# A change to a kernel

A Trainium2 kernel in Tile. Each change is traced through the code before it is run; then its result is given, and at the end why.

## The inputs

From the reference program:

~~~python
D_MODEL = 1024
BATCH = 1
SEQ = 256
DEPTH = 2
MIX_W = D_MODEL // 4
N_BRANCH = 4
CHUNK = 64
EPS = 1e-6
ROPE_BASE = 10000.0
CONV_K = 4
RET_HEADS = 4
RET_DK = MIX_W // RET_HEADS
RET_DV = MIX_W // RET_HEADS
SSD_HEADS = 4
SSD_P = MIX_W // SSD_HEADS
SSD_N = 128
SSD_GROUPS = 2
SSD_CONV_CH = MIX_W + 2 * SSD_GROUPS * SSD_N
GLA_HEADS = 4
GLA_DK = MIX_W // (2 * GLA_HEADS)
GLA_DV = MIX_W // GLA_HEADS
GLA_RANK = 16
GLA_TAU = 16.0
ML_HEADS = 4
ML_DK = MIX_W // ML_HEADS
ML_DV = MIX_W // ML_HEADS
D_FF = 2816
N_EXPERTS = 8
TOP_K = 2
EXPERT_FF = 2816
IN_SIZES = (
    MIX_W, MIX_W, MIX_W, MIX_W,
    MIX_W, SSD_CONV_CH, SSD_HEADS,
    GLA_HEADS * GLA_DK, GLA_HEADS * GLA_DK, MIX_W, MIX_W, GLA_RANK,
    2 * MIX_W, MIX_W, MIX_W, ML_HEADS, ML_HEADS,
    N_BRANCH * D_MODEL,
)
IN_COLS = sum(IN_SIZES)
kernel_name = 'hybrid_parallel_mixers_moe'
~~~

The reference program's inputs, by name, type and shape:

~~~text
x: float32 [1, 256, 1024]
mix_norm_g: float32 [2, 1024]
w_in: float32 [2, 1024, 7964]
ret_norm_g: float32 [2, 256]
ssd_conv_w: float32 [2, 4, 768]
ssd_conv_b: float32 [2, 768]
ssd_dt_bias: float32 [2, 4]
ssd_a_log: float32 [2, 4]
ssd_d: float32 [2, 4]
ssd_norm_g: float32 [2, 256]
gla_w_alpha: float32 [2, 16, 128]
gla_b_alpha: float32 [2, 128]
gla_norm_g: float32 [2, 256]
ml_conv_w: float32 [2, 4, 512]
ml_conv_b: float32 [2, 512]
ml_b_i: float32 [2, 4]
ml_b_f: float32 [2, 4]
ml_norm_g: float32 [2, 256]
w_branch: float32 [2, 4, 256, 1024]
w_out: float32 [2, 1024, 1024]
ffn_norm_g: float32 [2, 1024]
ffn_w1: float32 [1, 1024, 2816]
ffn_w3: float32 [1, 1024, 2816]
ffn_w2: float32 [1, 2816, 1024]
router_w: float32 [1, 1024, 8]
moe_w1: float32 [1, 8, 1024, 2816]
moe_w3: float32 [1, 8, 1024, 2816]
moe_w2: float32 [1, 8, 2816, 1024]
final_norm_g: float32 [1024]
~~~

## The kernel

This version passes the check below. Parts that the changes do not touch are left out, as marked.

~~~python
from collections import deque
from contextlib import ExitStack
import numpy as np
import concourse.bass as bass
import concourse.tile as tile
from concourse import mybir
from concourse._compat import with_exitstack
F32 = mybir.dt.float32
F32R = mybir.dt.float32r
I32 = mybir.dt.int32
BF16 = mybir.dt.bfloat16
U32 = mybir.dt.uint32
AF = mybir.ActivationFunctionType
OP = mybir.AluOpType
AX = mybir.AxisListType
PSUM = bass.MemoryType.PSUM
P = 128
D = 1024
S = 256
L = 2
KT = D // P
MW = 256
FF = 2816
NE = 8
EPS = 1e-6
BIG = 1e30
C_RQ, C_RK, C_RV, C_RG = 0, 256, 512, 768
# ... lines 28 to 38 stand in the diff
    f32 = np.float32
    half = 32
    inv = (10000.0 ** (-np.arange(half, dtype=np.float64) / half)).astype(f32)
    ang = np.arange(S, dtype=f32)[:, None] * inv[None, :]
    cos = np.cos(ang.astype(np.float64)).T
    sin = np.sin(ang.astype(np.float64)).T
    cols = {}
    cols["ident"] = np.eye(P)
# ... lines 47 to 56 left out
    cols["ones"] = np.ones((P, P))
    m = np.where(j > i, BIG, 0.0)
    cols["posmask"] = np.concatenate([m, np.zeros((P, P)), m], 1)
    cols["iota"] = np.tile(np.arange(P)[None, :], (P, 1))
# ... lines 61 to 73 left out
    order = ("ident", "iota", "tris", "ones", "tri", "hmask", "posmask", "gmask", "cos", "sin", "perm", "decay")
    offs, at = {}, 0
    for k in order:
        v = cols[k]
        offs[k] = (at, v.shape[1])
        at += v.shape[1]
# ... lines 80 to 82 left out
def _bcast(ap, dims):
    return bass.AP(tensor=ap.tensor, offset=ap.offset, ap=[[0, P]] + dims)
WARM = 10
ORDERED = {mybir.EngineType.DVE, mybir.EngineType.Activation}
class Load:
    def __init__(self, src, shape, use, axis=0, extra=None):
# ... lines 89 to 97 stand in the diff
    def step(self, now):
        try:
            n = next(self.gen)
            self.due = now + (1500 * n if n else 700)
        except StopIteration:
            self.done = True
class Trunk:
    def __init__(self, ctx, tc, a, out):
# ... lines 106 to 118 stand in the diff
        self.mixc = mixc
        self.mixk = mixc.tile([P, C_ARRAY.shape[1] - C_KEEP], F32, name="mixk")
        self.free, self.debt = deque("A"), 0
        self.n, self.now, self.active = 0, 0, []
    def num(self):
        self.n += 1
        return self.n
    def psum(self, shape=(P, 512)):
        return self.ps.tile(list(shape), F32, tag="ps", name=f"ps{self.num()}")
    def c(self, name):
        o, n = C_OFFS[name]
        return self.keep[:, o:o + n] if o < C_KEEP else self.mixk[:, o - C_KEEP:o - C_KEEP + n]
    def block(self, name, dt=F32):
        return self.wst.tile([P, 2048], dt, tag="blk", bufs=BLOCKS, name=f"{name}{self.num()}")
    def chunks(self, n, kind="A"):
        if n > 0:
            self.free.extend(kind * n)
        for _ in range(-n):
            if self.free:
                self.free.pop()
            else:
# ... lines 140 to 151 stand in the diff
                self.debt -= 1
            else:
                self.free.append(ld.kind)
        def prepare(n):
            fetch()
            while len(cut) < min(n, len(halves)):
                ld, i = halves[len(cut)]
                cut.append(self.cut(ld, i))
                if i == 1:
                    back(ld)
                fetch()
        at = 0
        self.prepare = lambda n: prepare(at + n)
        for e in plan:
            if isinstance(e, Side):
                self.spawn(e)
            elif isinstance(e, Load):
                for i in range(2):
                    prepare(at + AHEAD + 1)
                    e.use(i, *cut[at])
                    cut[at] = None
# ... lines 173 to 181 stand in the diff
            else:
                e()
        while self.active:
            self.tick(True)
    def spawn(self, sd):
        self.active.append(sd)
        sd.step(self.now)
    def tick(self, force=False):
        for sd in list(self.active):
            if not sd.done and (force or sd.due <= self.now):
                sd.step(self.now)
        self.active = [sd for sd in self.active if not sd.done]
    def finish(self, sd):
        for _ in range(1000):
            if sd.done:
                return
# ... lines 198 to 209 stand in the diff
        a, b = ld.shape
        if ld.axis == 0:
            a //= 2
            src = ld.raw[:, i * a:(i + 1) * a]
        else:
            b //= 2
            src = ld.raw[:, :, i * b:(i + 1) * b]
        more = 28 if ld.extra is not None else 0
        w = b + more
        parts = []
        for k in ("hi", "lo"):
            t = self.parts.tile([P, HALF], F32R, tag=k, bufs=SPL, name=f"{k}{self.num()}")
            parts.append(t[:, :a * w].rearrange("p (a b) -> p a b", a=a))
        hi, lo = parts
        nc = self.nc
        self.split(hi[:, :, :b], lo[:, :, :b], src)
        if more:
            self.split(hi[:, :, b:], lo[:, :, b:], self.narrow[ld.extra][:, i * a:(i + 1) * a])
        return hi, lo
    def split(self, hi, lo, src):
# ... lines 230 to 239 left out
    def tiles(self, outs, stats, movs, start, stop):
        for g, (a, b) in enumerate(zip(stats, movs)):
            gs = slice(SUB * g, SUB * g + SUB)
            ins = self.nc.tensor.matmul(outs[gs], a, b, start=start, stop=stop, tile_position=(0, SUB * g))
            self.tc.keep_in_program_order(ins)
        self.now += max(200, movs[0].free_size() * 1.676)
        self.tick()
    def warm(self, n):
        nc = self.nc
        pt = self.psum()
        for _ in range(n):
# ... lines 251 to 270 left out
    def load_gain(self, name, l, queue=None):
        src = self.a[name]
        if len(src.shape) == 2:
            src = src[l]
# ... lines 275 to 277 left out
    def load_tables(self):
# ... lines 279 to 282 left out
        rows = self.mixc.tile([102, P], F32, name="rows")
# ... lines 284 to 294 left out
        self.rows = rows
# ... lines 296 to 300 left out
    def load_narrow(self, l):
        raw = self.mixc.tile([P, KT, 28], F32, tag="narrow", bufs=1, name=f"narrow{l}")
# ... lines 303 to 311 left out
        pt = self.psum()
        nc.tensor.transpose(pt[:, :102], self.rows, self.c("ident")[:102, :102])
# ... lines 314 to 321 left out
        self.nc.scalar.activation(self.hg, self.hg, AF.Copy, scale=0.25)
    def rsqrt(self, out, ss, n):
        nc = self.nc
        sh = list(ss.shape)
# ... lines 326 to 340 left out
    def norm(self, gain, h=None):
        nc = self.nc
        n = self.num()
        if h is None:
            h = self.block("h").rearrange("p (a d) -> p a d", a=2)
        for t in range(2):
            s = self.act.tile([P, 1], F32, tag="s", bufs=2, name=f"s{t}_{n}")
            r = self.act.tile([P, 1], F32, tag="rstd", bufs=2, name=f"rstd{t}_{n}")
            nc.vector.tensor_add(s, self.ss[:, t, 0:1], self.ss[:, t, 1:2])
            self.rsqrt(r, s, D)
            for u in range(2):
                us = slice(u * 512, (u + 1) * 512)
                nc.vector.scalar_tensor_tensor(h[:, t, us], self.x[:, t, us], r, gain[:, us], op0=OP.mult, op1=OP.mult)
        return h
# ... lines 355 to 361 left out
                    self.nc.tensor.transpose(pt[:, k], h[:, t, (q + k) * P:(q + k + 1) * P], self.c("ident"))
# ... lines 363 to 368 left out
    def w_cols(self, w, c0, n, k0=0, k1=KT):
        return w.rearrange("(k p) c -> p k c", p=P)[:, k0:k1, c0:c0 + n]
    def proj_cm(self, w, c0, hT, done):
        st = {}
        def use(u, wh, wl):
            if u == 0:
                st["pt"] = self.psum((P, 2, S))
            hi, lo = hT()
            for k in range(KT):
                self.mm3(st["pt"][:, u], wh[:, k], wl[:, k], hi[:, k], lo[:, k], k == 0, k == KT - 1)
            if u == 1:
                done(st.pop("pt"))
        return [Load(self.w_cols(w, c0, 256), (KT, 256), use, axis=1)]
    def proj_tm(self, w, c0, hT, done):
        st = {}
        def use(k0, i, wh, wl):
            if k0 + i == 0:
                st["pt"] = [self.psum(), self.psum()]
            hi, lo = hT()
            for t in range(2):
                sl = slice(t * P, (t + 1) * P)
                for k in range(2):
                    kk = k0 + 2 * i + k
                    self.mm3(st["pt"][t], hi[:, kk, sl], lo[:, kk, sl], wh[:, k], wl[:, k], kk == 0, kk == KT - 1)
            if k0 + 2 * i == KT - 2:
                done(st.pop("pt"))
# ... lines 395 to 397 left out
        self.nc.tensor.transpose(out, col.to_broadcast([P, P]), self.c("ident"))
    def rows_of(self, col, hh):
        pt = self.psum()
# ... lines 401 to 403 left out
    def decays(self, rows, cols):
        nc = self.nc
        d = self.mo.tile([P, 384], F32, tag="dec", bufs=2, name=f"dec_{self.num()}")
        pm = self.c("posmask")
        nc.vector.scalar_tensor_tensor(d[:, :256], rows, cols[0], pm[:, :256], op0=OP.subtract, op1=OP.add)
        nc.vector.scalar_tensor_tensor(d[:, 256:], rows[:, P:], cols[1], pm[:, 256:], op0=OP.subtract, op1=OP.add)
        nc.scalar.activation(d, d, AF.Exp, scale=-1.0)
# ... lines 411 to 413 left out
        pt = self.psum()
# ... lines 415 to 424 left out
    def head_norm(self, y, o, gs, scale=None):
# ... lines 426 to 433 left out
        nc.vector.tensor_reduce(ss, sq, axis=AX.X, op=OP.add)
# ... lines 435 to 465 left out
    def mixers(self, l):
        nc, a, tc = self.nc, self.a, self.tc
        w = a["w_in"][l]
        ident = self.c("ident")
        G = {}
        plan = []
        add = plan.append
        T = lambda shape, name, bufs=1, dt=F32, tag=None: G["mp"].tile(
            list(shape), dt, tag=tag or name, bufs=bufs, name=f"{name}{l}")
        gs_tile = lambda name: T((P, 2, MW), name, 2, tag="gs")
# ... lines 476 to 490 left out
            G["mp"] = G["si"].enter_context(tc.tile_pool(name=f"mix{l}", bufs=1))
# ... lines 492 to 640 left out
            def go():
                yield 1
                G["gqk"] = gqk = T((P, 2, S), "gqk")
                nc.scalar.activation(gqk[:, 0], pt[:, 0], AF.Copy, scale=32.0 ** -0.5)
                nc.vector.tensor_copy(gqk[:, 1], pt[:, 1])
            add_side("gqk", go())
        def gla_scores():
            yield from wait("gqk")
# ... lines 649 to 664 left out
            yield from wait("gv")
# ... lines 666 to 738 left out
                    G["gs" + name] = gs = gs_tile("gs" + name)
# ... lines 740 to 759 left out
                def go():
                    if b0 == 0:
                        G["mqk"] = cm_tile("mqk", 4)
                    yield 1
                    yield from self.conv(pt, b0, 60 + l * 16, 92 + l * 4, 4, G["mqk"])
                add_side(f"mqk{b0}", go())
            return done
        def mlstm():
            for n in ("narrow", "mqk0", "mqk2"):
                yield from wait(n)
            cc, mcol, em, mqk = G["cc"], G["mcol"], G["em"], G["mqk"]
            yield from wait("mv")
# ... lines 772 to 775 left out
            for hh in range(4):
                rows = self.rows_of(mcol, hh)
                r0 = 64 * (hh % 2)
                sc = self.scores(mqk[r0:r0 + 64, 2 + hh // 2], mqk[r0:r0 + 64, hh // 2])
# ... lines 780 to 800 left out
        def ssd_conv(b0):
            def done(pt):
                def go():
                    if b0 == 0:
                        G["xbc"] = cm_tile("xbc", 6)
                    yield 1
                    yield from self.conv(pt, b0, l * 24, 48 + l * 6, 6, G["xbc"])
                add_side(f"xbc{b0}", go())
            return done
        def ssd():
            for n in ("narrow", "xbc0"):
                yield from wait(n)
# ... lines 813 to 823 left out
            for n in ("xbc2", "xbc4"):
                yield from wait(n)
            o, late = out_tile(), None
            for g in range(2):
                sc = self.scores(xbc[:, 2 + g], xbc[:, 4 + g])
                for hh in (2 * g, 2 * g + 1):
                    rows = self.rows_of(cum, hh)
# ... lines 831 to 857 left out
        def rotary(b):
            def done(pt):
                def go():
# ... lines 861 to 878 left out
        def retention():
            for n in ("rqk0", "rqk2"):
                yield from wait(n)
            rr, dec = G["rr"], self.c("decay")
            yield from wait("rv")
            o, late = out_tile(), None
            for hh in range(4):
                r0 = 64 * (hh % 2)
                sc = self.scores(rr[r0:r0 + 64, 2 + hh // 2], rr[r0:r0 + 64, hh // 2])
# ... lines 888 to 901 left out
        def need(*names):
            def go():
                for n in names:
                    self.finish(sides[n])
            add(go)
        gates = {}
        def gate(n, kb):
            def done(pt):
                def go():
                    yield 1
                    gates[n, kb] = g = self.mo.tile([P, 2, S], F32, tag="gate", bufs=GATES, name=f"gate{l}_{n}_{kb}")
                    nc.scalar.activation(g, pt, AF.Tanh, scale=0.5)
# ... lines 914 to 918 left out
        def branch(kb):
            def use(q, wh, wl):
# ... lines 921 to 924 left out
                yh, yl = G["yh"], G["yl"]
# ... lines 926 to 933 left out
                def go():
                    m = G["me"].tile([P, 4, S], F32, tag="m", bufs=2, name=f"m{l}_{kb}_{q}")
                    yield 1
                    for n2 in range(2):
                        for n in (2 * n2, 2 * n2 + 1):
                            nc.vector.scalar_tensor_tensor(m[:, n], gates[n, kb][:, q], 1.0, pts[n2][:, n % 2],
                                                           op0=OP.add, op1=OP.mult)
                    nc.gpsimd.tensor_tensor(m[:, 0:2], m[:, 0:2], m[:, 2:4], op=OP.add)
                    nc.gpsimd.tensor_tensor(m[:, 0], m[:, 0], m[:, 1], op=OP.add)
                    yield 1
                    self.split(G["mh"][:, kb + q], G["ml"][:, kb + q], m[:, 0])
# ... lines 945 to 972 left out
        for b in (0, 2):
            plan += self.proj_cm(w, C_MQK + b * P, hT, ml_conv(b))
# ... lines 975 to 977 left out
        plan += self.proj_tm(w, C_MV, hT, values("m", 3, "ml"))
        plan += self.proj_cm(w, C_GQ, hT, gla_qk)
        plan += self.proj_tm(w, C_GV, hT, values("g", 2, "silu"))
        need("ssd")
        for b in (0, 2):
            plan += self.proj_cm(w, C_RQ + b * P, hT, rotary(b))
        spawn("ret", retention)
        plan += self.proj_tm(w, C_RV, hT, values("r", 0, "silu"))
        plan += gate_loads(0)
        add(to_merge)
        add(branch(0))
# ... lines 989 to 996 stand in the diff
            add(lambda: self.chunks(-1))
        add(end)
        return plan
    def residual_loads(self, aT, w, before):
        wv = w.rearrange("(k p) d -> p k d", p=P)
        st = {}
        def use(c, k0, i, wh, wl):
            if c == 0:
                before(k0 + 2 * i)
            if k0 + i == 0:
                st[c] = [self.psum() for _ in range(2)]
            ah, al = aT()
            for t in range(2):
                sl = slice(t * P, (t + 1) * P)
                for k in range(2):
                    kk = k0 + 2 * i + k
                    self.mm3(st[c][t], ah[:, kk, sl], al[:, kk, sl], wh[:, k], wl[:, k], kk == 0, kk == KT - 1)
            if k0 + 2 * i == KT - 2:
                def go():
                    if c == 0:
                        yield 1
                    for t in range(2):
                        self.add_x(t, c, st[c][t])
# ... lines 1020 to 1022 left out
    def ffn(self, l):
        nc, a, tc = self.nc, self.a, self.tc
        w1, w3, w2 = a["ffn_w1"][l // 2], a["ffn_w3"][l // 2], a["ffn_w2"][l // 2]
        w2v = w2.rearrange("(f p) d -> p f d", p=P)
        NF = FF // 256
        G, plan, gch = {}, [], {}
        hT = lambda: G["hT"]
        def begin():
            G["so"] = ExitStack()
            G["fp"] = G["so"].enter_context(tc.tile_pool(name=f"ffn{l}", bufs=2))
# ... lines 1033 to 1036 left out
        def up(f):
            got = []
            def done(pt):
# ... lines 1040 to 1042 left out
                def go():
                    yield 1
                    tiles = [G["fp"].tile([P, 2, S], dt, tag=n, name=f"{n}{l}_{f}")
                             for n, dt in (("g", F32), ("gh", F32R), ("gl", F32R))]
                    g, gh, gl = tiles
                    nc.scalar.activation(g, got[0], AF.Silu)
                    nc.vector.tensor_mul(g, g, got[1])
                    yield 0
                    self.split(gh, gl, g)
                    G[f] = gh, gl
# ... lines 1053 to 1055 left out
        def down(f):
            def use(u, wh, wl):
                self.finish(gch[f])
                if f == 0 and u == 0:
                    G["acc"] = [[self.psum() for _ in range(2)] for _ in range(2)]
                gh, gl = G[f]
                for t in range(2):
                    sl = slice(t * P, (t + 1) * P)
                    for c in range(2):
                        cs = slice(c * 512, (c + 1) * 512)
                        self.mm3(G["acc"][t][c], gh[:, u, sl], gl[:, u, sl], wh[:, 0, cs], wl[:, 0, cs],
                                 f == 0 and u == 0, f == NF - 1 and u == 1)
            return Load(w2v[:, 2 * f:2 * f + 2], (2, D), use)
# ... lines 1069 to 1073 left out
        plan.append(begin)
        for f in range(NF):
            plan += up(f)
            if f:
                plan.append(down(f - 1))
        plan.append(down(NF - 1))
        plan.append(end)
        return plan
    def route(self, l):
        nc, a = self.nc, self.a
        ident = self.c("ident")
# ... lines 1085 to 1091 stand in the diff
        self.turned(h, lambda q, t, pt: nc.scalar.activation(hT[:, q, t], pt, AF.Copy))
        self.rows_in_parts(h)
        nc.scalar.dma_start(self.kept.rearrange("p (a d) -> p a d", a=2), h)
        pl = self.psum()
        lg = T((P, 2, NE), "lg")
        for t in range(2):
            for k in range(KT):
                nc.tensor.matmul(pl[:, t * NE:(t + 1) * NE], hT[:, k, t * P:(t + 1) * P], self.rw[:, k],
                                 start=k == 0, stop=k == KT - 1)
        nc.vector.tensor_copy(lg, pl[:, :2 * NE].rearrange("p (t e) -> p t e", t=2))
        self.warm(6)
        iota = self.c("iota")
        io = iota[:, None, :NE].to_broadcast([P, 2, NE])
        io8 = T((P, 2, NE), "io8")
        nc.vector.tensor_scalar(io8, io, -float(NE), None, op0=OP.add)
        tb = lambda ap: ap[:, :, None].to_broadcast([P, 2, NE])
        tops, ohs = [], []
        cur = lg
        for r in range(2):
            m, i_ = T((P, 2), f"m{r}"), T((P, 2), f"i{r}")
            c, oh = T((P, 2, NE), f"c{r}"), T((P, 2, NE), f"oh{r}")
            nc.vector.tensor_reduce(m, cur, axis=AX.X, op=OP.max)
            nc.vector.tensor_tensor(c, cur, tb(m), op=OP.is_equal)
            nc.vector.tensor_mul(c, c, io8)
            nc.vector.tensor_reduce(i_, c, axis=AX.X, op=OP.min)
            nc.vector.tensor_tensor(oh, io8, tb(i_), op=OP.is_equal)
            if r == 0:
                cur = T((P, 2, NE), "lg2")
                nc.vector.scalar_tensor_tensor(cur, oh, -3e38, lg, op0=OP.mult, op1=OP.add)
            tops.append(m)
            ohs.append(oh)
        sel_ = T((P, 2, NE), "sel", F32R)
        sel = sel_.bitcast(F32)
        nc.vector.tensor_add(sel_, ohs[0], ohs[1])
        pk = self.psum()
        tris, ones = self.ranks[:, :P], self.ranks[:, P:]
        pv = [pk[:, i * NE:(i + 1) * NE] for i in range(3)]
        nc.tensor.matmul(pv[0], tris, sel_[:, 0], start=True, stop=True)
        nc.tensor.matmul(pv[1], ones, sel_[:, 0], start=True, stop=False)
        nc.tensor.matmul(pv[1], tris, sel_[:, 1], start=False, stop=True)
        self.slot = slot = T((P, 2, NE), "slot")
# ... lines 1133 to 1145 stand in the diff
            nc.scalar.activation(e2, e2, AF.Exp)
            pool.tensor_scalar(gw[:, 0], e2, 1.0, None, op0=OP.add)
            nc.vector.reciprocal(gw[:, 0], gw[:, 0])
            pool.tensor_tensor(gw[:, 1], gw[:, 0], e2, op=OP.mult)
            self.gate = gate = T((P, 2, NE), "gate")
            for r in range(2):
                pool.tensor_tensor(ohs[r], ohs[r], tb(gw[:, r]), op=OP.mult)
# ... lines 1153 to 1305 stand in the diff
                    nc.vector.tensor_add(xs, pt, xs)
                    if last:
                        self.squares(t, c)
        def go(name, s, gen):
            st[name, s] = sd = Side(gen)
            self.spawn(sd)
# ... lines 1312 to 1351 stand in the diff
                us = slice(u * 512, (u + 1) * 512)
                queue.dma_start(ov[:, t, us], y[:, t, us])
@with_exitstack
def trunk(ctx, tc, a, out):
    t = Trunk(ctx, tc, a, out)
    plan = [t.load_x, "fetch", lambda: t.load_narrow(0), lambda: t.chunks(2), "fetch", t.load_tables]
    for l in range(L):
        plan += t.mixers(l)
        if l == 0:
            plan.append(lambda: t.load_narrow(1))
        if l % 2 == 0:
            plan += t.ffn(l)
        else:
            plan += t.moe(l)
    t.run(plan)
    t.moe_rest(L - 1)
# ... lines 1368 to 1387 left out
~~~

## The check

Each version is built for the chip and then run in the instruction-level simulator with its race detector on. The run must end, and the outputs must be finite and agree with the reference within bounds. A version can fail by a data race, a semaphore race, a deadlock, NaN or inf, wrong values, a read of memory that it has not written, or a refusal by the build. The simulator fills memory that was never written with NaN and refuses most reads of bytes that still belong to an earlier tile. Tile gives a tile its slot at its first write; tiles of one tag take their slots in the order in which the code first writes them, while other ready work may be reordered; a deadlock over slots is found when the kernel is built.

## Change 1, to the kernel above

~~~diff
--- before.py
+++ after.py
@@ -28,11 +28,16 @@
 C_SZ, C_XBC, C_DT = 1024, 1280, 2048
 C_GQ, C_GK, C_GV, C_GR, C_GA = 2052, 2180, 2308, 2564, 2820
 C_MQK, C_MV, C_MO, C_MI, C_MF, C_GATE = 2836, 3348, 3604, 3860, 3864, 3868
-SPL, AHEAD, GATES, BLOCKS, MORE = 4, 2, 5, 10, 1
+SPL, AHEAD, GATES, BLOCKS = 4, 2, 5, 10
 HALF = 4 * 284
-SUB, CAP, TEAM = 32, 96, 4
+SUB, CAP, TEAM, FULL = 32, 64, 4, 2
 SLOTS = CAP * TEAM
 ROUNDS = SLOTS // P
+WIDE = SLOTS + FULL * SUB
+TEAMS = NE // TEAM
+PASSES = S // CAP
+WEIGHTS = 5
+GS = 5
 COLS = ((0, 1024), (1024, 1024), (2048, 768))
 LEVELS = (128, 64, 32, 16, 8, 4, 2, 1)
 def _constants():
@@ -89,9 +94,8 @@
         self.src, self.shape, self.use, self.axis, self.extra = src, shape, use, axis, extra
         self.raw = None
 class Step:
-    def __init__(self, srcs, shape, use):
-        self.use = use
-        self.parts = [Load(src, shape, None) for src in srcs]
+    def __init__(self, src, n, use):
+        self.src, self.n, self.use = src, n, use
 class Side:
     def __init__(self, gen):
         self.gen, self.due, self.done = gen, 0, False
@@ -106,13 +110,13 @@
         self.ctx, self.tc, self.nc, self.a, self.out = ctx, tc, tc.nc, a, out
         pool = lambda name, **kw: ctx.enter_context(tc.tile_pool(name=name, **kw))
         self.const = pool("const", bufs=1)
-        self.wst = pool("wst", bufs=1)
         self.ps = pool("ps", bufs=8, space=PSUM)
         self.act = pool("act", bufs=1)
         self.x = self.const.tile([P, 2, D], F32, name="x")
         self.ss = self.const.tile([P, 2, 2], F32, name="ss")
         self.keep = self.const.tile([P, C_KEEP], F32, name="keep")
         self.cutting = ExitStack()
+        self.wst = self.cutting.enter_context(tc.tile_pool(name="wst", bufs=1))
         self.parts = self.cutting.enter_context(tc.tile_pool(name="parts", bufs=1))
         self.mixed = ExitStack()
         mixc = self.mixed.enter_context(tc.tile_pool(name="mixc", bufs=1))
@@ -140,12 +144,15 @@
                 self.debt += 1
     def run(self, plan):
         cuts = [e for e in plan if isinstance(e, Load)]
-        loads = [ld for e in plan for ld in ([e] if isinstance(e, Load) else e.parts if isinstance(e, Step) else [])]
+        loads = [e for e in plan if isinstance(e, (Load, Step))]
         halves = [(ld, i) for ld in cuts for i in range(2)]
         cut, fetched = [], [0]
         def fetch():
             while fetched[0] < len(loads) and self.free:
-                self.fetch(loads[fetched[0]], self.free.popleft())
+                ld = loads[fetched[0]]
+                if isinstance(ld, Step) != (self.free[0] == "W"):
+                    break
+                self.fetch(ld, self.free.popleft())
                 fetched[0] += 1
         def back(ld):
             if self.debt:
@@ -173,9 +180,8 @@
                     at += 1
             elif isinstance(e, Step):
                 fetch()
-                e.use([ld.raw for ld in e.parts])
-                for ld in e.parts:
-                    back(ld)
+                e.use(e.raw)
+                back(e)
                 fetch()
             elif e == "fetch":
                 fetch()
@@ -198,12 +204,14 @@
             self.tick(True)
         raise RuntimeError("a chain does not end")
     def fetch(self, ld, kind):
+        ld.kind = kind
+        if kind == "W":
+            raw = self.quads.tile([P, TEAM, 1024], F32, tag="quad", bufs=WEIGHTS, name=f"quad{self.num()}")
+            ld.raw = raw[:, :, :ld.n]
+            self.nc.sync.dma_start(ld.raw, ld.src)
+            return
         a, b = ld.shape
-        ld.kind = kind
-        if kind == "A":
-            raw = self.block("raw")
-        else:
-            raw = self.more.tile([P, 2048], F32, tag="raw", bufs=MORE, name=f"raw{self.num()}")
+        raw = self.block("raw")
         ld.raw = raw[:, :a * b].rearrange("p (a b) -> p a b", a=a)
         self.nc.sync.dma_start(ld.raw, ld.src)
     def cut(self, ld, i):
@@ -989,8 +997,6 @@
         for kb in range(2, KT, 2):
             plan += gate_loads(kb)
             add(branch(kb))
-        if l == L - 1:
-            add(lambda: self.chunks(4))
         plan += self.residual_loads(lambda: (G["mh"], G["ml"]), a["w_out"][l], lambda k: need_now(
             f"merge{k}_0", f"merge{k}_1"))
         if l < L - 1:
@@ -1085,7 +1091,7 @@
         mp = self.mp
         T = lambda shape, name, dt=F32: mp.tile(list(shape), dt, tag=name, name=name)
         self.warm(WARM)
-        early = lambda n: mp.tile([P, 8, SLOTS], F32, tag="gT", bufs=3, name=n).rearrange("p a b -> p (a b)")[:, :2048]
+        early = lambda n: mp.tile([P, 8, WIDE], F32, tag="gT", bufs=3, name=n).rearrange("p a b -> p (a b)")[:, :2048]
         h = self.norm(self.gains["ffn_norm_g", l], early("h_moe").rearrange("p (a d) -> p a d", a=2))
         self.load_gain("final_norm_g", 0)
         hT = early("hT_moe").rearrange("p (k s) -> p k s", k=KT)
@@ -1133,13 +1139,44 @@
         nc.vector.scalar_tensor_tensor(slot, pk[:, :2 * NE].rearrange("p (t e) -> p t e", t=2), 1.0, sel,
                                        op0=OP.add, op1=OP.mult)
         nc.vector.tensor_scalar(slot, slot, -1.0, None, op0=OP.add)
+        def share(n, count):
+            sh = {}
+            TT = lambda shape, name, dt=F32: mp.tile(list(shape), dt, tag=f"{name}_{n}", name=f"{name}_{n}")
+            v = nc.vector
+            big, pre = TT((P, NE), "big"), TT((P, NE), "pre")
+            v.tensor_scalar(big, count, float(CAP), None, op0=OP.is_gt)
+            b4, p4 = [t_.rearrange("p (s e) -> p s e", s=TEAMS) for t_ in (big, pre)]
+            nc.gpsimd.memset(p4[:, :, 0:1], 0.0)
+            v.tensor_copy(p4[:, :, 1:2], b4[:, :, 0:1])
+            for i in range(2, TEAM):
+                v.tensor_add(p4[:, :, i:i + 1], p4[:, :, i - 1:i], b4[:, :, i - 1:i])
+            sh["of"] = of = TT((P, FULL, NE), "of")
+            for j in range(FULL):
+                v.scalar_tensor_tensor(of[:, j], pre, float(j), big, op0=OP.is_equal, op1=OP.mult)
+            def rest():
+                who, wi = TT((P, FULL, TEAMS, TEAM), "who"), TT((P, FULL * TEAMS), "wi")
+                for j in range(FULL):
+                    v.tensor_tensor(who[:, j], of[:, j].rearrange("p (s e) -> p s e", s=TEAMS),
+                                    iota[:, None, :TEAM].to_broadcast([P, TEAMS, TEAM]), op=OP.mult)
+                v.tensor_reduce(wi, who.rearrange("p j s e -> p (j s) e"), axis=AX.X, op=OP.add)
+                sh["who"] = TT((P, FULL * TEAMS), "whoi", I32)
+                v.tensor_copy(sh["who"], wi)
+                sh["done"], sh["left"] = TT((P, NE), "done"), TT((P, NE), "left")
+                v.tensor_add(sh["done"], of[:, 0], of[:, 1])
+                v.tensor_scalar(sh["done"], sh["done"], float(SUB), float(CAP), op0=OP.mult, op1=OP.add)
+                v.tensor_tensor(sh["left"], count, sh["done"], op=OP.subtract)
+                most = TT((P, 1), "most")
+                v.tensor_reduce(most, sh["left"], axis=AX.X, op=OP.max)
+                v.tensor_scalar(most, most, 0.0, None, op0=OP.max)
+                sh["most"] = TT((P, 1), "mosti", I32)
+                v.tensor_copy(sh["most"], most)
+            sh["rest"] = rest
+            return sh
+        self.share = share
         def later():
             nc.tensor.matmul(pv[2], ones, sel_[:, 0], start=True, stop=False)
             nc.tensor.matmul(pv[2], ones, sel_[:, 1], start=False, stop=True)
-            cmax = T((P, 1), "cmax")
-            nc.vector.tensor_reduce(cmax, pv[2], axis=AX.X, op=OP.max)
-            self.ci = T((P, 1), "ci", I32)
-            nc.vector.tensor_copy(self.ci, cmax)
+            self.shares = [share(0, pv[2])]
             e2, gw = T((P, 2), "e2"), T((P, 2, 2), "gw")
             pool = nc.gpsimd
             pool.tensor_tensor(e2, tops[1], tops[0], op=OP.subtract)
@@ -1153,153 +1190,218 @@
             pool.tensor_tensor(gate, ohs[0], ohs[1], op=OP.add)
         self.later = later
     def rows_in_parts(self, h):
-        self.hh, self.hl = [[self.mp.tile([P, D], F32R, tag="g", bufs=2 * ROUNDS, name=f"{n}{self.num()}")
+        self.hh, self.hl = [[self.mp.tile([P, D], F32R, tag="g", bufs=GS, name=f"{n}{self.num()}")
                              for _ in range(2)] for n in ("hh", "hl")]
         for t in range(2):
             self.nc.scalar.activation(self.hh[t], h[:, t], AF.Copy)
             (self.nc.vector, self.nc.gpsimd)[t].tensor_tensor(self.hl[t], h[:, t], self.hh[t].bitcast(F32),
                                                               op=OP.subtract)
-    def experts(self, l, first):
+    def experts(self, l, n, first):
         nc, a = self.nc, self.a
         e0 = l // 2
         ident, iota = self.c("ident"), self.c("iota")
-        w1, w3, w2 = a["moe_w1"][e0], a["moe_w3"][e0], a["moe_w2"][e0]
-        w2v = [w2[e].rearrange("(f p) d -> p f d", p=P) for e in range(NE)]
+        w1, w3 = [a[w][e0].rearrange("e (k p) c -> k p e c", p=P) for w in ("moe_w1", "moe_w3")]
+        w2 = a["moe_w2"][e0].rearrange("e (f p) d -> f p e d", p=P)
         T = lambda shape, name, bufs=1, dt=F32: self.mp.tile(list(shape), dt, tag=name, bufs=bufs,
                                                              name=f"{name}{self.num()}")
         whose = lambda r: [(TEAM * r + g) * SUB // CAP for g in range(TEAM)]
+        half_of, full_of = [0, 0, 1, 1], [0, 1, 0, 1]
         st = {}
+        def extra():
+            of = self.shares[n]["of"]
+            z = T((P, 2, NE), "z")
+            nc.vector.tensor_scalar(z, self.slot, 1.0 - CAP, None, op0=OP.add)
+            for name, src in (("zo", z), ("go", self.gate)):
+                mix = T((P, 2, FULL, NE), "mix", 2)
+                for t in range(2):
+                    nc.vector.tensor_tensor(mix[:, t], src[:, t, None, :].to_broadcast([P, FULL, NE]), of, op=OP.mult)
+                st[name] = out = T((P, 2, FULL, TEAMS), name)
+                nc.vector.tensor_reduce(out.rearrange("p t j s -> p (t j s)"),
+                                        mix.rearrange("p t j (s e) -> p (t j s) e", s=TEAMS), axis=AX.X, op=OP.add)
+        def hot(s):
+            e = s * TEAM
+            pm = st["pm", s] = T((P, 2, SLOTS + P), "pm", 2, F32R)
+            for t in range(2):
+                nc.vector.tensor_tensor(pm[:, t, :SLOTS].rearrange("p (e s) -> p e s", e=TEAM),
+                                        self.slot[:, t, e:e + TEAM, None].to_broadcast([P, TEAM, CAP]),
+                                        iota[:, None, :CAP].to_broadcast([P, TEAM, CAP]), op=OP.is_equal)
+        def hot_extra(s):
+            pm = st["pm", s]
+            for t in range(2):
+                for c in range(2):
+                    o = SLOTS + c * FULL * SUB
+                    nc.vector.tensor_tensor(pm[:, t, o:o + FULL * SUB].rearrange("p (j i) -> p j i", j=FULL),
+                                            st["zo"][:, t, :, s, None].to_broadcast([P, FULL, SUB]),
+                                            iota[:, None, 1:1 + SUB].to_broadcast([P, FULL, SUB]), op=OP.is_equal)
         def gather(s):
-            slot, e = self.slot, s * TEAM
-            pm = st["pm", s] = T((P, 2, TEAM, CAP), "pm", 2, F32R)
-            for t in range(2):
-                nc.vector.tensor_tensor(pm[:, t], slot[:, t, e:e + TEAM, None].to_broadcast([P, TEAM, CAP]),
-                                        iota[:, None, :CAP].to_broadcast([P, TEAM, CAP]), op=OP.is_equal)
-            flat = [pm[:, t].rearrange("p e s -> p (e s)") for t in range(2)]
-            X = st["X", s] = T((P, KT, SLOTS), "X", 2)
+            pm = st["pm", s]
+            X = st["X", s] = T((P, KT, WIDE), "X", 2)
+            rows = [(self.hh[0], 0), (self.hh[1], 1), (self.hl[0], 0), (self.hl[1], 1)]
             yield 1
             for k in range(KT):
                 pt = self.psum((P, SLOTS))
                 ks = slice(k * P, (k + 1) * P)
-                for i, (src, t) in enumerate(((self.hh, 0), (self.hh, 1), (self.hl, 0), (self.hl, 1))):
-                    nc.tensor.matmul(pt, src[t][:, ks], flat[t], start=i == 0, stop=i == 3)
-                yield 1
+                for i, (src, t) in enumerate(rows):
+                    nc.tensor.matmul(pt, src[:, ks], pm[:, t, :SLOTS], start=i == 0, stop=i == 3)
+                yield 0
                 if k % 2:
-                    nc.vector.tensor_copy(X[:, k], pt)
+                    nc.vector.tensor_copy(X[:, k, :SLOTS], pt)
                 else:
-                    nc.scalar.activation(X[:, k], pt, AF.Copy)
+                    nc.scalar.activation(X[:, k, :SLOTS], pt, AF.Copy)
+        def gather_extra(s):
+            pm, X = st["pm", s], st["X", s]
+            rows = [(self.hh[0], 0), (self.hh[1], 1), (self.hl[0], 0), (self.hl[1], 1)]
+            pt = self.psum((P, KT, FULL * SUB))
+            for k in range(KT):
+                ks = slice(k * P, (k + 1) * P)
+                for i, (src, t) in enumerate(rows):
+                    nc.tensor.matmul(pt[:, k], src[:, ks], pm[:, t, SLOTS:WIDE], start=i == 0, stop=i == 3)
+                yield 0
+            nc.vector.tensor_copy(X[:, :, SLOTS:], pt)
+        def both(s):
+            yield from gather(s)
+            yield from gather_extra(s)
         def spread(s):
             pm, e = st["pm", s], s * TEAM
-            flat = [pm[:, t].rearrange("p e s -> p (e s)") for t in range(2)]
-            pg = T((P, 2, TEAM, CAP), "pg")
-            for t in range(2):
-                nc.vector.tensor_tensor(pg[:, t], pm[:, t].bitcast(F32),
+            pg = T((P, 1024), "g", GS)[:, :2 * (SLOTS + P)].rearrange("p (t s) -> p t s", t=2)
+            for t in range(2):
+                nc.vector.tensor_tensor(pg[:, t, :SLOTS].rearrange("p (e s) -> p e s", e=TEAM),
+                                        pm[:, t, :SLOTS].bitcast(F32).rearrange("p (e s) -> p e s", e=TEAM),
                                         self.gate[:, t, e:e + TEAM, None].to_broadcast([P, TEAM, CAP]), op=OP.mult)
+                for c in range(2):
+                    o = SLOTS + c * FULL * SUB
+                    view = lambda x: x[:, t, o:o + FULL * SUB].rearrange("p (j i) -> p j i", j=FULL)
+                    nc.vector.tensor_tensor(view(pg), view(pm.bitcast(F32)),
+                                            st["go"][:, t, :, s, None].to_broadcast([P, FULL, SUB]), op=OP.mult)
             yield 2
-            pT = st["pT", s] = T((P, ROUNDS, 2, P), "pT", 2, F32R)
-            gs = st["gs", s] = T((P, ROUNDS), "gs", 2)
-            ps = self.psum((P, ROUNDS))
-            pgf = [pg[:, t].rearrange("p e s -> p (e s)") for t in range(2)]
-            for r in range(ROUNDS):
+            pT = st["pT", s] = T((P, ROUNDS + 2, 2, P), "pT", 2, F32R)
+            nc.gpsimd.memset(pT[:, ROUNDS:].bitcast(F32), 0.0)
+            gs = st["gs", s] = T((P, ROUNDS + 1), "gs", 2)
+            ps = self.psum((P, ROUNDS + 1))
+            for r in range(ROUNDS + 1):
                 rs = slice(r * P, (r + 1) * P)
                 for t in range(2):
-                    nc.tensor.matmul(ps[:, r:r + 1], pgf[t][:, rs], self.c("ones")[:, :1], start=t == 0, stop=t == 1)
+                    nc.tensor.matmul(ps[:, r:r + 1], pg[:, t, rs], self.c("ones")[:, :1], start=t == 0, stop=t == 1)
             yield 1
             nc.vector.tensor_copy(gs, ps)
-            for r in range(ROUNDS):
+            for r in range(ROUNDS + 1):
                 rs = slice(r * P, (r + 1) * P)
                 pt = self.psum((P, 2, P))
                 for t in range(2):
-                    nc.tensor.transpose(pt[:, t], flat[t][:, rs].bitcast(F32), ident)
+                    nc.tensor.transpose(pt[:, t], pm[:, t, rs].bitcast(F32), ident)
                 yield 1
-                nc.vector.tensor_copy(pT[:, r], pt)
+                if r < ROUNDS:
+                    nc.vector.tensor_copy(pT[:, r], pt)
+                else:
+                    for c in range(2):
+                        cs = slice(c * FULL * SUB, (c + 1) * FULL * SUB)
+                        nc.vector.tensor_copy(pT[cs, ROUNDS + c], pt[cs])
+        def pick(s, raw, n_):
+            if ("who", s) not in st:
+                who = self.shares[n]["who"]
+                why = "an index of a team"
+                for j, eng in enumerate((mybir.EngineType.DVE, mybir.EngineType.Activation)):
+                    for s_ in range(TEAMS):
+                        i = j * TEAMS + s_
+                        st["who", s_] = st.get(("who", s_), []) + [nc.values_load(
+                            who[0:1, i:i + 1], engines=(eng,), min_val=0, max_val=TEAM - 1,
+                            skip_runtime_bounds_check_because=why)]
+            own = T((P, FULL, 1024), "own", 2)
+            v0, v1 = st["who", s]
+            nc.vector.tensor_copy(own[:, 0:1, :n_], raw[:, bass.ds(v0, 1)])
+            nc.scalar.activation(own[:, 1:2, :n_], raw[:, bass.ds(v1, 1)], AF.Copy)
+            return own[:, :, :n_]
+        def round_(outs, stat, raw, own, w, begins, ends):
+            for h in range(2):
+                hs = slice(h * w, (h + 1) * w)
+                for r in range(ROUNDS):
+                    self.tiles(outs[h, r], [stat[:, i:i + SUB] for i in range(P * r, P * r + P, SUB)],
+                               [raw[:, e, hs] for e in whose(r)], begins, ends)
+            self.tiles(outs["full"], [stat[:, SLOTS + SUB * j:SLOTS + SUB * j + SUB] for j in full_of],
+                       [own[:, j, c * w:(c + 1) * w] for c, j in zip(half_of, full_of)], begins, ends)
         def up(s, ci):
-            c0, n = COLS[ci]
+            c0, n_ = COLS[ci]
+            w_2 = n_ // 2
             got = {}
-            def use(w_, j, raws):
-                if w_ + j + ci == 0:
-                    self.finish(st["gather", s])
-                X = st["X", s]
-                if j == 0:
-                    for h in range(2):
-                        for r in range(ROUNDS):
-                            got[w_, h, r] = self.psum()[:, :n // 2]
-                for u in range(2):
-                    k = 2 * j + u
-                    for h in range(2):
-                        hs = slice(h * n // 2, (h + 1) * n // 2)
-                        for r in range(ROUNDS):
-                            at = [P * r + SUB * g for g in range(TEAM)]
-                            self.tiles(got[w_, h, r], [X[:, k, i:i + SUB] for i in at],
-                                       [raws[e][:, u, hs] for e in whose(r)], k == 0, k == KT - 1)
-                if j == KT // 2 - 1:
+            def use(w_, k, raw):
+                if k == 0:
+                    if w_ + ci == 0:
+                        self.finish(st["gather", s])
+                    got[w_] = {key: self.psum()[:, :w_2] for key in
+                               [(h, r) for h in range(2) for r in range(ROUNDS)] + ["full"]}
+                round_(got[w_], st["X", s][:, k], raw, pick(s, raw, n_), w_2, k == 0, k == KT - 1)
+                if k == KT - 1:
+                    if s + ci + w_ == 0:
+                        self.finish(st["gather", 1])
+                        go("spread", 1, spread(1))
                     st["act", s, ci, w_] = sd = Side((silu, act)[w_](s, ci, got))
                     self.spawn(sd)
-            return [Step([self.w_cols(w[s * TEAM + e], c0, n, 2 * j, 2 * j + 2) for e in range(TEAM)], (2, n),
-                         lambda raws, w_=w_, j=j: use(w_, j, raws))
-                    for w_, w in enumerate((w1, w3)) for j in range(KT // 2)]
+            return [Step(w[k, :, s * TEAM:(s + 1) * TEAM, c0:c0 + n_], n_, lambda raw, w_=w_, k=k: use(w_, k, raw))
+                    for w_, w in enumerate((w1, w3)) for k in range(KT)]
+        def halves(s, ci):
+            w = COLS[ci][1] // 2
+            g = st["g", s, ci]
+            return [((h, r), g[r][:, h * w:(h + 1) * w]) for h in range(2) for r in range(ROUNDS)] + [
+                ("full", g[ROUNDS][:, :w])]
         def silu(s, ci, got):
-            c0, n = COLS[ci]
-            g = st["g", s, ci] = [T((P, 1024), "g", 2 * ROUNDS) for _ in range(ROUNDS)]
-            for h in range(2):
-                for r in range(ROUNDS):
-                    nc.scalar.activation(g[r][:, h * n // 2:(h + 1) * n // 2], got[0, h, r], AF.Silu)
+            st["g", s, ci] = [T((P, 1024), "g", GS) for _ in range(ROUNDS)] + [T((P, 512), "g2", 2)]
+            for key, gv in halves(s, ci):
+                nc.scalar.activation(gv, got[0][key], AF.Silu)
             yield 0
         def act(s, ci, got):
-            c0, n = COLS[ci]
-            g = st["g", s, ci]
-            gT = st["gT", s, ci] = T((P, 8, SLOTS), "gT", 3)
-            for h in range(2):
-                for r in range(ROUNDS):
-                    gv = g[r][:, h * n // 2:(h + 1) * n // 2]
-                    nc.vector.tensor_mul(gv, gv, got[1, h, r])
-            nb = n // 2 // P
-            for h in range(2):
-                for r in range(ROUNDS):
-                    yield 1
-                    pt = self.psum((P, 4, P))
-                    for b in range(nb):
-                        nc.tensor.transpose(pt[:, b], g[r][:, (h * nb + b) * P:(h * nb + b + 1) * P], ident)
+            w = COLS[ci][1] // 2
+            nb = w // P
+            gT = st["gT", s, ci] = T((P, 8, WIDE), "gT", 3)
+            for key, gv in halves(s, ci):
+                nc.vector.tensor_mul(gv, gv, got[1][key])
+            for key, gv in halves(s, ci):
+                yield 1
+                pt = self.psum((P, 4, P))
+                for b in range(nb):
+                    nc.tensor.transpose(pt[:, b], gv[:, b * P:(b + 1) * P], ident)
+                if key == "full":
+                    for c in range(2):
+                        cs = slice(c * FULL * SUB, (c + 1) * FULL * SUB)
+                        nc.scalar.activation(gT[:, c * nb:(c + 1) * nb, SLOTS:], pt[:, :nb, cs], AF.Copy)
+                else:
+                    h, r = key
                     nc.scalar.activation(gT[:, h * nb:(h + 1) * nb, r * P:(r + 1) * P], pt[:, :nb], AF.Copy)
         def down(s):
-            def use(j, raws):
-                if j == 0:
-                    st["y", s] = [[self.psum() for _ in range(2)] for _ in range(ROUNDS)]
-                y = st["y", s]
-                for u in range(2):
-                    fb = 2 * j + u
-                    ci = min(fb // 8, 2)
-                    if fb % 8 == 0:
-                        self.finish(st["act", s, ci, 1])
-                    gT = st["gT", s, ci][:, fb - 8 * ci]
-                    for c in range(2):
-                        cs = slice(c * 512, (c + 1) * 512)
-                        for r in range(ROUNDS):
-                            at = [P * r + SUB * g for g in range(TEAM)]
-                            self.tiles(y[r][c], [gT[:, i:i + SUB] for i in at], [raws[e][:, u, cs] for e in whose(r)],
-                                       fb == 0, fb == FF // P - 1)
-                if j == FF // P // 2 - 1:
+            def use(fb, raw):
+                if fb == 0:
+                    st["y", s] = {key: self.psum() for key in
+                                  [(c, r) for c in range(2) for r in range(ROUNDS)] + ["full"]}
+                ci = min(fb // 8, 2)
+                if fb % 8 == 0:
+                    self.finish(st["act", s, ci, 1])
+                last = fb == FF // P - 1
+                round_(st["y", s], st["gT", s, ci][:, fb - 8 * ci], raw, pick(s, raw, D), D // 2, fb == 0, last)
+                if last:
                     self.spawn(Side(scatter(s)))
-            return [Step([w2v[s * TEAM + e][:, 2 * j:2 * j + 2] for e in range(TEAM)], (2, D),
-                         lambda raws, j=j: use(j, raws)) for j in range(FF // P // 2)]
+            return [Step(w2[fb, :, s * TEAM:(s + 1) * TEAM], D, lambda raw, fb=fb: use(fb, raw))
+                    for fb in range(FF // P)]
         def scatter(s):
             y, pT, gs = st.pop(("y", s)), st["pT", s], st["gs", s]
-            last = s == NE // TEAM - 1
+            last = s == TEAMS - 1
             parts = {}
-            for c in range(2):
-                for r in range(ROUNDS):
-                    part = T((P, 1024), "g", 2 * ROUNDS, F32R)
-                    yh, yl = parts[c, r] = part[:, :512], part[:, 512:]
-                    sc = gs[:, r:r + 1]
-                    nc.scalar.activation(yh, y[r][c], AF.Copy, scale=sc)
-                    nc.vector.scalar_tensor_tensor(yl, y[r][c], sc, yh.bitcast(F32), op0=OP.mult, op1=OP.subtract)
+            for key in list(y):
+                if key == "full":
+                    r, (yh, yl) = ROUNDS, [T((P, 512), "g2", 2, F32R) for _ in range(2)]
+                else:
+                    part = T((P, 1024), "g", GS, F32R)
+                    r, yh, yl = key[1], part[:, :512], part[:, 512:]
+                parts[key] = yh, yl
+                sc = gs[:, r:r + 1]
+                nc.scalar.activation(yh, y[key], AF.Copy, scale=sc)
+                nc.vector.scalar_tensor_tensor(yl, y[key], sc, yh.bitcast(F32), op0=OP.mult, op1=OP.subtract)
             yield 0 if last else 4
             for c in range(2):
                 for t in range(2):
                     pt = self.psum()
-                    for r in range(ROUNDS):
-                        for i, part in enumerate(parts[c, r]):
-                            nc.tensor.matmul(pt, pT[:, r, t], part, start=r + i == 0, stop=r + i == ROUNDS)
+                    terms = [(pT[:, r, t], p_) for r in range(ROUNDS) for p_ in parts[c, r]]
+                    terms += [(pT[:, ROUNDS + c, t], p_) for p_ in parts["full"]]
+                    for i, (to, part) in enumerate(terms):
+                        nc.tensor.matmul(pt, to, part, start=i == 0, stop=i == len(terms) - 1)
                     if not last:
                         yield 1
                     xs = self.x[:, t, c * 512:(c + 1) * 512]
@@ -1312,40 +1414,47 @@
         plan = []
         if first:
             plan += first
-        plan.append(lambda: (go("gather", 0, gather(0)), self.finish(st["gather", 0])))
+        plan.append(lambda: (hot(0), go("gather", 0, both(0))))
         if first:
             plan.append(lambda: self.later())
-        for s in range(NE // TEAM):
-            if s == 0:
-                plan.append(lambda: (go("gather", 1, gather(1)), go("spread", 0, spread(0)), go("spread", 1, spread(1))))
+        plan.append(lambda: (extra(), hot_extra(0), self.shares[n]["rest"](), self.finish(st["gather", 0])))
+        plan.append(lambda: (hot(1), hot_extra(1), go("gather", 1, both(1)), go("spread", 0, spread(0))))
+        for s in range(TEAMS):
             for ci in range(len(COLS)):
                 plan += up(s, ci)
             plan.append(lambda s=s: self.finish(st["spread", s]))
+            if s == 0 and n == 0:
+                plan.append(self.shares_left)
             plan += down(s)
         return plan
     def moe(self, l):
         def begin():
             self.mixed.close()
             self.cutting.close()
+            self.quads = self.ctx.enter_context(self.tc.tile_pool(name="quads", bufs=1))
             self.mp = self.ctx.enter_context(self.tc.tile_pool(name="moe", bufs=1))
-            self.more = self.ctx.enter_context(self.tc.tile_pool(name="more", bufs=1))
-            self.chunks(2)
-            self.chunks(MORE, "B")
-        return self.experts(l, [begin, "fetch", lambda: self.route(l)])
+            self.free, self.debt = deque("W" * WEIGHTS), 0
+        return self.experts(l, 0, [begin, "fetch", lambda: self.route(l)])
+    def shares_left(self):
+        for n in range(1, PASSES):
+            self.shares.append(self.share(n, self.shares[-1]["left"]))
+            self.shares[-1]["rest"]()
     def moe_rest(self, l):
-        most = self.nc.values_load(self.ci[0:1, 0:1], min_val=0, max_val=S)
-        for n in range(CAP, S, CAP):
-            with self.tc.If(most > n):
-                self.nc.vector.tensor_scalar(self.slot, self.slot, -float(CAP), None, op0=OP.add)
-                again = self.mp.tile([P, 8, SLOTS], F32, tag="gT", bufs=3, name=f"again{n}")
+        for n in range(1, PASSES):
+            most = self.nc.values_load(self.shares[n - 1]["most"][0:1, 0:1], min_val=0, max_val=S)
+            with self.tc.If(most > 0):
+                self.nc.vector.tensor_tensor(self.slot, self.slot, self.shares[n - 1]["done"][:, None, :].to_broadcast(
+                    [P, 2, NE]), op=OP.subtract)
+                again = self.mp.tile([P, 8, WIDE], F32, tag="gT", bufs=3, name=f"again{n}")
                 again = again.rearrange("p a b -> p (a b)")[:, :2048]
                 self.nc.sync.dma_start(again, self.kept)
                 self.rows_in_parts(again.rearrange("p (a d) -> p a d", a=2))
-                self.run(self.experts(l, None))
+                self.run(self.experts(l, n, None))
     def final(self):
         nc = self.nc
         g = self.gains["final_norm_g", 0]
-        y = self.norm(g)
+        y = self.mp.tile([P, 8, WIDE], F32, tag="gT", bufs=3, name="out_rows").rearrange("p a b -> p (a b)")[:, :2048]
+        y = self.norm(g, y.rearrange("p (a d) -> p a d", a=2))
         ov = self.out.rearrange("o (t p) d -> p (o t) d", p=P)
         for t in range(2):
             for u, queue in enumerate((nc.sync, nc.scalar)):
~~~

### Trace

1. The diff, hunk by hunk.
   - Constants: CAP 96→64, FULL=2, so SLOTS=256, ROUNDS=2, WIDE=320, TEAMS=2, PASSES=4, WEIGHTS=5, GS=5.
   - `Step`, `run`, `fetch`: one quad DMA [P,4,n] per Step, token kind "W", tag `quad`.
   - `__init__`: `wst` moves into `self.cutting`.
   - `mixers`: `chunks(4)` is removed.
   - `route`: `early` narrows; `share(n, count)` adds tiles tagged `big_n`, `pre_n`, `of_n`, and, in `rest`, `who_n`, `wi_n`, `whoi_n`, `done_n`, `left_n`, `most_n`, `mosti_n`.
   - `rows_in_parts`, `experts`: tag `g` has 5 slots; `g2`, `own`, `mix`, `z`, `zo`, `go` are new; five PSUM banks per product.
   - `moe`, `shares_left`, `moe_rest`, `final`: pool `quads`, shares for passes 1 to 3, the `If` bodies, and the final rows in `gT`.

2. Token flow. Could a Step be fetched into a closed pool? `if isinstance(ld, Step) != (self.free[0] == "W"): break` stops at the first Step while tokens are "A". `begin` closes `mixed`, then `cutting` (parts, then wst), opens `quads` and `moe`, and sets `deque("W" * WEIGHTS)` with debt 0. Five tokens face five `quad` slots, and `back(e)` returns one after `e.use`. In a later `run` the five tokens are back and each Step begins with `fetch()`. That ordering holds.

3. Space at the MoE peak, in bytes per partition. Before: wst 81920, more 8192, gT 36864, X 24576, pm 6144, pg 3072, pT 6144, g 24576; total 191488. After: quads 81920, gT 30720, X 20480, pm 6144, pT 8192, g 20480, g2 4096, own 16384; total 188416. The small share and mix tiles add roughly 2 KiB, which stays below the former sum.

4. Share arithmetic. `big` is count > 64; `pre` is a prefix within a team of four; `of[j]` is (pre==j)*big, so it is one-hot or zero. `done` = 64 + 32*(of0+of1). `zo` is slot−63 for the chosen expert, compared with iota 1..32, hence slots 64..95. An unselected token gives −64 and an unchosen expert 0, so neither matches. `count` is in PSUM with an SBUF partner, so there is only one PSUM input. The numbers agree.

5. Expert layout. `whose(0)` = 0,0,1,1 and `whose(1)` = 2,2,3,3. The "full" bank holds, by quadrant, (c0,j0), (c0,j1), (c1,j0), (c1,j1). `act` copies `pt[:, :nb, cs]` into `gT[..., SLOTS:]`, restoring 32j+i for either half; with ci=2, nb=3 and blocks 0..5 serve fb 16..21. `scatter` uses `pT[:, ROUNDS + c]`, whose other 64 partitions the memset clears, with `gs[:, ROUNDS]` in the same 64c+32j+i order. The Trainium skill says that `first_mm` clears one bank over the quadrants written only, so the four column groups keep separate bits.

6. Slots of `g`. hh0, hh1, hl0, hl1 and pg0 fill five. pg1 needs one of these slots, and spread(1) starts only after `self.finish(st["gather", 1])`. Scatter(0) takes four parts; silu(1,0) comes about 34000 units later while scatter needs about 12000. PSUM: five accumulators, one gather bank and one spread bank make seven of eight. No cycle arises here.

7. Index registers. `st["who", s_]` collects the DVE value first and the Activation value second; `pick` uses v0 on vector and v1 on scalar. `whoi_0` is written by `rest` before the first `pick`. For n=0 this closes.

8. How often does `rest` run for each n? For n=0: once, from `self.shares[n]["rest"]()` in the plan. For n=1,2,3: `shares_left` runs `self.shares.append(self.share(n, self.shares[-1]["left"]))` followed by `self.shares[-1]["rest"]()`. Then `moe_rest` runs `self.run(self.experts(l, n, None))`, whose lambda `(extra(), hot_extra(0), self.shares[n]["rest"](), ...)` sits outside `if first`. So `rest` is traced twice for each of them.

9. What the second run allocates. `TT` calls `mp.tile(..., tag=f"{name}_{n}")` in a pool with bufs=1. The second `rest` for n=1 makes a new `left_1`, with one slot, already held by the old `left_1`. Does anything still read the old one later? `share(2, self.shares[-1]["left"])` bound the old `left_1` tile as `count`. Its first `rest` reads it inside `shares_left`. Its second `rest`, traced in the `If` body of pass 2, reads it again: `v.tensor_tensor(sh["left"], count, sh["done"], ...)`. Replacing `sh["left"]` in the dictionary does not alter that closure.

10. The order by hand.
   - Main body: old `left_1` is written and takes the slot.
   - Body of `If` n=1: new `left_1` is written; it needs the slot, so it needs the release of old `left_1`.
   - That release depends on every accessor, including the read in the body of `If` n=2.
   - Body n=2 follows body n=1: each body is scheduled as a unit, and the load of `most` for n=2 reads the new `mosti_1`, itself computed from the new `left_1`.

   The first write waits on a read that waits on that write. The same shape recurs for `left_2` between passes 2 and 3. Both bodies are always traced, whatever the routing data, so an untaken branch does not remove the cycle.

11. Could it instead show as a stale read? That would require the new tile to receive the slot while the old one still has an outstanding reader; the release rule forbids it. Other duplicated tags, such as `done_1` and `whoi_1`, have no reader of the old tile after the second write, since later code looks them up in `sh`.

12. Remaining places. `final` writes all 2048 columns it sends out, and its `gT` slot comes free after the last down product. The memset through `pT[:, ROUNDS:].bitcast(F32)` feeds an F32R matmul; the Trainium skill does not say whether a builder objects. The lines of `squares` and `load_gain` are left out, so whether they draw on `wst` is not decided here.

13. Weighing. The layout and arithmetic hold on the printed lines. The certain fault is the repeated `rest` for n≥1 with a one-slot `left_n` whose old tile has a later reader. It is independent of data and should be found while the kernel is being built, as a slot deadlock.

Verdict before the run: it deadlocks (chance of passing: 6 in 100).

### Result

The version deadlocked.

~~~text
DeadlockException: Deadlock detected!
Tile left_1_12258 (needed by I-12218, BassTileConditionalBlock from kernel.py::1445) is waiting for a slot of tag 'left_1' (without tag= or offset=, a tile's tag is its name) of pool 'moe' (bufs=1); all of that tag's slots are held by left_1_9551.
If the tiles on a line above must be live at the same time, raise bufs= for their tag or give some of them another tag.
  line 1493, in kernel: with tile.TileContext(nc) as tc:
~~~

## Trying a fix

Steps 8 to 10 found this fault. The waiting tile `left_1_12258` is the second `rest`'s tile, needed by conditional block I-12218. The holder `left_1_9551` comes from `shares_left`. Passes from 1 on must skip that second `rest`; `shares_left` must keep its own.

~~~diff
--- before.py
+++ after.py
@@ -1418,5 +1418,5 @@
         if first:
             plan.append(lambda: self.later())
-        plan.append(lambda: (extra(), hot_extra(0), self.shares[n]["rest"](), self.finish(st["gather", 0])))
+        plan.append(lambda: (extra(), hot_extra(0), n == 0 and self.shares[n]["rest"](), self.finish(st["gather", 0])))
         plan.append(lambda: (hot(1), hot_extra(1), go("gather", 1, both(1)), go("spread", 0, spread(0))))
         for s in range(TEAMS):
~~~

Each `rest` is now traced once, so every one-slot share tag has one tile and the cycle over `left_1`, and likewise `left_2`, is gone. Passes 1 to 3 read `done`, `most` and `who` from `shares_left`. No tile or space is added. The remaining risk is a fault that the deadlock hid: another slot cycle in the `If` bodies, the register-indexed copies, or the memset feeding an F32R matmul. Chance of passing: 72 in 100.

The patched version passed the check.

The pass confirms that one `rest` per share cures the slot cycle; the hidden faults that the forecast feared did not show, though the patched version was not run on a chip. The patch gives up no part of the change and adds no order. The forecast says "Passes 1 to 3 read `done`, `most` and `who` from `shares_left`"; pass 1 takes `done` and `most` from `shares[0]`, whose `rest` runs in the plan.

## Why change 1 failed

The deciding rule is Tile's: a slot of a tag is given again only after the last access to the tile that holds it, even where that access lies in a later `If` body. Before the change, `later` made `cmax` and `ci` once, and `moe_rest` loaded `most` once, ahead of all the bodies. The rebuilt plan did allocate one-slot tiles, such as `pg` in `spread`, but no read of an earlier `pg` waited on the first write of the next one.

On a chip. The build stops while the instructions are being ordered, so no program exists and nothing reaches a chip.

The trace in hindsight. The verdict was right. Steps 8 to 10 decided it, and they hold. The message confirms the tag, the pool, `bufs=1` and the conditional block; it does not name the blocking reader, which is read from the code. Recounted: 191488 and 188416 bytes in step 3, and in step 6 about 34300 units (8 steps of five calls at 858) against 12000. The cycle on `left_2` in step 10 was not shown by itself. The pass of the patched version settles the doubts of steps 3, 6 and 12 for the build and the simulator only; step 12 rests partly on left-out lines.

To carry over. When a closure that allocates one-buffer tiles is called from a plan that is rebuilt for later passes, count its calls per tag, and look for any access to an earlier tile that comes after the first write of the tile that needs its slot, for instance through a captured argument in a later block.
